# A change to a kernel

A Trainium2 kernel in Tile. Each change is traced through the code before it is run; then its result is given, and at the end why.

## The inputs

From the reference program:

~~~python
D_MODEL = 1024
BATCH = 1
SEQ = 256
DEPTH = 2
POOL_WINDOWS = (2, 4, 8, 16)
POOL_GROUP = 64
POOL_WIDTH = POOL_GROUP * len(POOL_WINDOWS)
ATTN_HEADS = 4
ATTN_HEAD_DIM = 64
ATTN_WIDTH = ATTN_HEADS * ATTN_HEAD_DIM
IDX_HEADS = 8
IDX_DIM = 64
TOPK_MAX = 256
Q_BLOCK = 128
HGRN_HEADS = 4
HGRN_EXPAND = 128
HGRN_HEAD_V = 128
HGRN_KW = HGRN_HEADS * HGRN_EXPAND
HGRN_VW = HGRN_HEADS * HGRN_HEAD_V
HGRN_CHUNK = 64
KEY_MAX = 1.0 - 1e-6
REL_BUCKETS = 32
REL_MAX_DIST = 128
D_FF = 2816
N_SUB = 3
DN_ALPHA = (2 * DEPTH) ** 0.25
DN_BETA = (8 * DEPTH) ** -0.25
LN_EPS = 1e-5
RMS_EPS = 1e-6
MIX_WIDTH = POOL_WIDTH + ATTN_WIDTH + HGRN_VW
MIX_IN_WIDTHS = (POOL_WIDTH, ATTN_WIDTH, ATTN_WIDTH, ATTN_WIDTH, IDX_HEADS * IDX_DIM, IDX_DIM, IDX_HEADS,
                 HGRN_KW, HGRN_KW, HGRN_VW, HGRN_VW, 3 * D_MODEL)
MIX_IN_WIDTH = sum(MIX_IN_WIDTHS)
MIX_SPLITS = tuple(int(s) for s in np.cumsum(MIX_IN_WIDTHS)[:-1])
GRID_W = 64
CTX_LEN = 256
N_ODD = DEPTH // 2
def setup_inputs(seed=0):
    out = dict(first_inputs(seed))
    for name, value in second_inputs(seed + 1).items():
        if name != "x":
            out[name + "_2"] = value
    return out
def setup_inputs(seed=0):
    import zlib
    import numpy as np
    out = dict(_drawn_inputs(seed))
    spreads = {}
    factors = {'b_ada': 4.404,
     'pool_scale': 8.0,
     'hgrn_lb': 8.0,
     'hgrn_norm_g': 8.0,
     'norm_ffn_g_2': 3.151,
     'ffn_conv_b_2': 7.749,
     'gla_ab_2': 8.0,
     'ml_conv_b_2': 8.0,
     'gla_norm_g_2': 7.296,
     'ml_norm_g_2': 4.635,
     'ssd_conv_b_2': 7.152,
     'ssd_d_2': 8.0,
     'ssd_norm_g_2': 3.626}
    for name, (base, spread) in spreads.items():
        noise = np.random.default_rng([zlib.crc32(name.encode()), seed]).standard_normal(out[name].shape)
        drawn = base * np.exp(spread * noise) if base else spread * noise
        out[name] = jnp.asarray(drawn.astype(out[name].dtype))
    for name, factor in factors.items():
        out[name] = (out[name] * factor).astype(out[name].dtype)
    return out
~~~

## The kernel

This version passes the check below. Parts that the changes do not touch are left out, as marked.

~~~python
import math
from contextlib import ExitStack
from itertools import chain, islice
import numpy as np
import concourse.bass as bass
import concourse.tile as tile
from concourse import mybir
from concourse._compat import with_exitstack
F32 = mybir.dt.float32
F32R = mybir.dt.float32r
U8 = mybir.dt.uint8
AF = mybir.ActivationFunctionType
OP = mybir.AluOpType
AX = mybir.AxisListType
T = 256
D = 1024
# ... lines 17 to 26 left out
EVEN_OFF = dict(gq=0, gk=256, gv=512, gg=1024, mq=1536, mk=2048, mv=2560, mo=3072, mg=3584)
MIX_OFF = dict(a=0, q=256, k=512, v=768, qi=1024, ki=1536, wi=1600, hq=1608, hf=2120, hi=2632, hg=3144, gates=3656)
def _consts():
# ... lines 30 to 32 left out
    parts = dict(
        ident=f(u == t), flip=f(u + t == 127), off4=0.25 * f(u != t),
# ... lines 35 to 44 left out
        same = (u // L) == (t // L)
# ... lines 46 to 53 left out
    offs = {k: i * 128 for i, k in enumerate(parts)}
    both = dict(ones=np.ones((128, 128), np.float32), cf=f(u <= t), sf=f(u > t), cb=f(u >= t), sb=f(u < t))
    lev = np.concatenate(levf + levb + list(both.values()), axis=1)
    boffs = {k: 1792 + i * 128 for i, k in enumerate(both)}
# ... lines 58 to 74 left out
_COLV = (
    ("c", 8), ("c_2", 8), ("c_ctx_2", 8), ("b_ada", 144), ("ln_g", 48), ("ln_b", 48), ("mod_b_2", 96),
# ... lines 77 to 93 left out
class _K:
    def __init__(self, ctx, tc, I, out, dbg=None):
        self.ctx, self.tc, self.nc, self.I, self.out, self.dbg = ctx, tc, tc.nc, I, out, dbg or {}
        en = ctx.enter_context
        self.cp = en(tc.tile_pool(name="consts", bufs=1))
        self.wraw = en(tc.tile_pool(name="wraw", bufs=3))
        self.wsp = en(tc.tile_pool(name="wsplit", bufs=3))
        self.st = en(tc.tile_pool(name="stream", bufs=1))
        self.pp = en(tc.tile_pool(name="psum", bufs=2, space=bass.MemoryType.PSUM))
        self.dram = en(tc.tile_pool(name="scratch", bufs=1, space=bass.MemoryType.DRAM))
        self.gp = None
# ... lines 105 to 111 stand in the diff
    def fill(self, units):
        self.credit += units
        while self.credit >= self.pace:
            self.credit -= self.pace
            next(self.filler, None)
# ... lines 117 to 130 left out
    def mm(self, out, lhsT, rhs, start=True, stop=True):
        self.nc.tensor.matmul(out, lhsT, rhs, start=start, stop=stop)
    def ps(self, shape, tag="mm"):
        return self.pp.tile(shape, F32, tag=tag, name=tag, bufs=dict(mm=2, acc=3, aux=2, gv=1)[tag])
    def tt(self, out, a, b, op, eng=None):
        (eng or self.nc.vector).tensor_tensor(out=out, in0=a, in1=b, op=op)
    def mul(self, out, a, b, eng=None):
        self.tt(out, a, b, OP.mult, eng)
    def add(self, out, a, b, eng=None):
        self.tt(out, a, b, OP.add, eng)
    def sub(self, out, a, b, eng=None):
        self.tt(out, a, b, OP.subtract, eng)
    def stt(self, out, a, s, b, op0, op1, **kw):
        self.nc.vector.scalar_tensor_tensor(out, a, s, b, op0=op0, op1=op1, **kw)
    def ts(self, out, a, s1, s2=None, op0=OP.mult, op1=OP.bypass, eng=None):
        if s2 is None:
            (eng or self.nc.vector).tensor_scalar(out, a, s1, None, op0=op0)
        else:
            (eng or self.nc.vector).tensor_scalar(out, a, s1, s2, op0=op0, op1=op1)
    def act(self, out, a, f=AF.Copy, **kw):
        self.nc.scalar.activation(out, a, f, **kw)
    def silu2(self, out, p, th):
        self.act(th, p, AF.Tanh, scale=0.5)
        self.stt(out, th, 1.0, p, OP.add, OP.mult)
# ... lines 155 to 157 left out
    def col(self, name, i, n=1):
        o = _COLO[name] + i
        return self.colv[:, o:o + n]
    def c(self, name):
        if name in _BOFF:
            return self.wr(name).bitcast(F32)
        o = _OFF[name]
        return self.small[:, o:o + 128]
    def wr(self, name):
        o = _BOFF[name]
        return self.lev[:, o:o + 128]
    def rows(self, pool, src, n, tag, bufs=1):
        t = pool.tile([128, n], F32, tag=tag, name=tag, bufs=bufs)
        self.nc.sync.dma_start(t, bass.AP(tensor=src.tensor, offset=src.offset, ap=[[0, 128], [1, n]]))
        return t
    def tmp(self, shape, tag="tof"):
        return self.st.tile(shape, F32, tag=tag, name=tag, bufs=2)
    def setup(self):
        nc, I, cp = self.nc, self.I, self.cp
        self.small = cp.tile([128, _SMALL.shape[1]], F32, name="small")
        self.ones1 = cp.tile([128, 1], F32, name="ones1")
        nc.vector.memset(self.ones1, 1.0)
        self.ident = self.c("ident")
        self.mhalf = cp.tile([128, 8], F32, name="mhalf")
        nc.vector.memset(self.mhalf, -0.5)
        self.colv = cp.tile([128, _NCOL], F32, name="colv")
        self.cond = cp.tile([128, 24], F32, name="cond")
        with self.tc.tile_pool(name="start", bufs=4) as self.sup:
            self.mods = {(l, j): [cp.tile([128, 8], F32, name=f"m{q}{l}{j}") for q in "AB"] for l in range(2) for j in range(3)}
            self.gates = {k: self.dram.tile([D], F32, name=f"gate{k[0]}{k[1]}") for k in self.mods}
            loads = self.start_loads()
            next(loads)
            raw = self.sup.tile([128, 1, 128], F32, tag="vraw", name="vraw", bufs=1)
            self.vectors(0, 1, raw, [nc.scalar, nc.sync],
                         lambda: nc.scalar.dma_start(self.small[:, :128], I["c_small"][:, :128]))
            self.run(loads)
            self.act(self.cond, self.col("c", 0, 24), AF.Silu)
            self.start_mod(*self.mods[0, 0])
        self.filler = self.all_mods()
    def more_setup(self, pool):
        nc, I, cp = self.nc, self.I, self.cp
        nb = -(-_NCOL // 128)
        raw = pool.tile([128, nb - 1, 128], F32, name="vraw")
        self.vectors(1, nb, raw, [nc.scalar])
        nc.sync.dma_start(self.small[:, 128:], I["c_small"][:, 128:])
        for n, k in (("hgrn_norm_g", 8), ("gla_norm_g_2", 4)):
            self.ts(self.col(n, 0, k), self.col(n, 0, k), 0.5)
# ... lines 205 to 210 left out
                raw = self.gp.tile([128, 1024], F32, tag="graw", name="craw", bufs=3)
                nc.sync.dma_start(raw[:, :m], src[:, o:o + m])
                nc.vector.tensor_copy(dst[:, o:o + m], raw[:, :m])
    def all_mods(self):
        second = self.second_mods()
        for k in self.mods:
# ... lines 217 to 223 stand in the diff
        nc = self.nc
        for name, size in _COLV:
            src, o, r = self.I[name], _COLO[name], 0
            while r < size:
                b, q = divmod(o + r, 128)
# ... lines 229 to 235 left out
        if loads is not None:
            loads()
        for b in range(b0, b1, 4):
            p = self.ps([128, 512], "aux")
            n = min(512, _NCOL - b * 128, (b1 - b) * 128)
            for o in range(0, n, 128):
                m = min(128, n - o)
                nc.tensor.transpose(p[:, o:o + m], raw[:m, b - b0 + o // 128], self.ident[:m, :m])
            nc.vector.tensor_copy(self.colv[:, b * 128:b * 128 + n], p[:, :n])
    def gemv(self, w, c0, conds):
        accs = [self.gp.tile([128, 512], F32, tag=f"acc{i}", name=f"acc{i}", bufs=1) for i in range(len(conds))]
        for k0 in range(0, KT, 2):
            raw = self.gp.tile([128, 2, 512], F32, tag="graw", name="graw", bufs=3)
            self.nc.sync.dma_start(raw, w[k0 * 128:(k0 + 2) * 128, c0:c0 + 512].rearrange("(a p) n -> p a n", p=128))
            for a in range(2):
                k = k0 + a
                for acc, cd in zip(accs, conds):
                    s = self.cond[:, cd + k:cd + k + 1]
                    if k == 0:
# ... lines 255 to 271 stand in the diff
        for h in range(2):
            for c in (1, 0):
                c0 = c * D + h * 512
                for k0 in range(0, KT, 4):
                    raw = self.sup.tile([128, 4, 512], F32, tag="sraw", name="sraw", bufs=8)
                    self.nc.sync.dma_start(raw, w[k0 * 128:(k0 + 4) * 128, c0:c0 + 512].rearrange("(a p) n -> p a n", p=128))
                    self.start += [(h, c, k0 + i, raw[:, i]) for i in range(4)]
                    yield
        self.x = self.st.tile([128, 2, D], F32, tag="r", name="r", bufs=1)
        self.nc.sync.dma_start(self.x, self.by_t(self.I["x"][0]))
    def start_mod(self, A, B):
        p = self.ps([128, 2, 8], "acc")
        for i, (h, c, k, raw) in enumerate(self.start):
# ... lines 285 to 289 left out
            elif k == 0:
                acc = self.sup.tile([128, 512], F32, tag="sacc", name="sacc", bufs=4)
                self.act(acc, raw, AF.Copy, scale=s)
            else:
                self.stt(acc, raw, s, acc, OP.mult, OP.add)
            if k == KT - 1:
                for j in range(4):
                    self.mm(o(j), acc[:, j * 128:(j + 1) * 128], self.ones1, False, i == len(self.start) - 1 and j == 3)
        for c, out, plus in ((1, A, 1.0), (0, B, 0.0)):
            self.stt(out, p[:, c], plus, self.col("b_ada", c * 8, 8), OP.add, OP.add)
# ... lines 300 to 306 stand in the diff
                self.nc.sync.dma_start(b, bias_src[:, s])
                self.add(b, b, p)
# ... lines 309 to 315 stand in the diff
        r = raw[:, :a * n].rearrange("p (a n) -> p a n", a=a)
        if prep is not None:
            prep(r)
        else:
            self.nc.sync.dma_start(r, src)
# ... lines 321 to 335 left out
    def kcols(self, w, c0, n):
        return w[:, c0:c0 + n].rearrange("(k p) n -> p k n", p=128)
# ... lines 338 to 340 left out
    def dense_T(self, hT, w, c0, n, evac, prep=None):
        for b in range(0, n, 256):
            m = min(256, n - b)
            r = self.load(self.kcols(w, c0 + b, m) if prep is None else None, (KT, m), prep)
            for i in range(0, m, 128):
# ... lines 346 to 348 left out
                evac((b + i) // 128, p)
                self.fill(1)
                yield
    def dense_rows(self, hT, w, c0, n, evac, prep=None):
        for b in range(0, n, 256):
            m = min(256, n - b)
            r = self.load(self.kcols(w, c0 + b, m) if prep is None else None, (KT, m), prep)
            ps = [self.ps([128, 256]) for _ in range(2)]
            for k0 in (0, 4):
                W = self.wsplit(r[:, k0:k0 + 4])
                for t in range(2):
                    s = slice(t * 128, t * 128 + 128)
# ... lines 361 to 364 left out
            for t in range(2):
                evac(b, m, t, ps[t][:, :m])
            self.fill(m / 128)
            yield
    def dense_out(self, stat, nk, w, evac, nt=2, both=False, tag="acc"):
# ... lines 370 to 372 left out
        tags = iter((tag, tag, "acc", "gv") * 2)
        acc = {}
        for kb, h in steps:
            m = min(4, nk - kb)
            if kb == 0:
                for t in range(nt):
                    acc[h, t] = self.ps([128, 512], next(tags))
                if nt == 2 and not both:
                    tags = iter((tag, tag))
# ... lines 382 to 384 left out
            for a, t in [(a, t) for t in range(nt) for a in range(m)] if last else [(a, t) for a in range(m) for t in range(nt)]:
                k = kb + a
                G = stat(k)
                s = slice(t * 128, t * 128 + 128)
# ... lines 389 to 391 left out
            if last:
                for t in range(nt):
                    evac(h, t, acc[h, t])
            yield
    def to_T(self, n, A, B, hT, full=None):
        for k0 in range(0, KT, 2):
            p = self.ps([128, 2, T], "aux")
            f = self.tmp([128, 2, T]) if full is None else full[:, k0:k0 + 2]
            for t in range(2):
                for k in (0, 1):
                    self.nc.tensor.transpose(p[:, k, t * 128:(t + 1) * 128],
                                             n[:, t, (k0 + k) * 128:(k0 + k + 1) * 128], self.ident)
            for k in (0, 1):
                a, b = A[:, k0 + k:k0 + k + 1], B[:, k0 + k:k0 + k + 1]
                if k:
                    self.ts(f[:, k], p[:, k], a, b, OP.mult, OP.add)
                else:
                    self.act(f[:, k], p[:, k], AF.Identity, scale=a, bias=b)
            self.split(hT.h[:, k0:k0 + 2], hT.l[:, k0:k0 + 2], f)
        return hT
    def rstd(self, out, var, eps):
        n = var.shape[-1]
        self.ts(out, var, eps, None, op0=OP.add)
# ... lines 415 to 417 left out
    def ffn(self, hT, w_in, w_out, post, tail, more):
        with self.tc.tile_pool(name="ffn", bufs=1) as fp:
            G = fp.tile([128, FT, T], F32R, name="gh")
            L = fp.tile([128, FT, T], F32R, name="gl")
            for j in range(0, FT, 2):
# ... lines 423 to 426 left out
                for i in range(2):
                    p = self.ps([128, 2, T])
                    m = slice(i * 128, i * 128 + 128)
                    for q, r in enumerate((rg, ru)):
# ... lines 431 to 439 left out
    def post_ln(self, i, x, Grow):
        r = self.st.tile([128, 2, D], F32, tag="r", name="r", bufs=1)
        stats = self.st.tile([128, 2, 2, 6], F32, tag="stats", name="stats", bufs=2)
        self.nc.sync.dma_start(r, x)
        G = self.rows(self.st, Grow, D, "G")
        for t in range(2):
            self.ts(r[:, t], r[:, t], ALPHA)
        def evac(h, t, acc):
            s = slice(h * 512, h * 512 + 512)
            u = self.tmp([128, 512])
            self.mul(u, acc, G[:, s])
            self.add(r[:, t, s], r[:, t, s], u)
            self.nc.vector.bn_stats(stats[:, t, h, :], r[:, t, s])
        def finish():
            mv = self.st.tile([128, 2, 4], F32, tag="mv", name="mv", bufs=2)
            for t in range(2):
                self.nc.vector.bn_aggr(mv[:, t, 0:2], stats[:, t])
                self.rstd(mv[:, t, 2:3], mv[:, t, 1:2], 1e-5)
                self.stt(mv[:, t, 3:4], mv[:, t, 0:1], -1.0, mv[:, t, 2:3], OP.mult, OP.mult)
                s = slice(0, 512)
                self.act(r[:, t, s], r[:, t, s], AF.Identity, scale=mv[:, t, 2:3], bias=mv[:, t, 3:4])
                s = slice(512, D)
                self.ts(r[:, t, s], r[:, t, s], mv[:, t, 2:3], mv[:, t, 3:4], OP.mult, OP.add)
            xn = self.dram.tile([128, 2, D], F32, name=f"xn{i}")
            def out(eng=self.nc.gpsimd):
                for h in range(2):
                    s = slice(h * 512, h * 512 + 512)
                    gb = self.st.tile([128, 2, 512], F32, tag="G", name="lngb", bufs=1)
                    for j, v in enumerate(("ln_g", "ln_b")):
                        src = self.I[v][i // 3, i % 3, s]
                        self.nc.sync.dma_start(gb[:, j], bass.AP(tensor=src.tensor, offset=src.offset, ap=[[0, 128], [1, 512]]))
                    for t in range(2):
                        self.mul(r[:, t, s], r[:, t, s], gb[:, 0], eng)
                        self.add(r[:, t, s], r[:, t, s], gb[:, 1], eng)
                        if i < 5:
                            self.nc.sync.dma_start(xn[:, t, s], r[:, t, s])
            return r, xn, out
        return evac, finish
    def first_mod(self, l, j):
        A, B = self.mods[l, j]
        w, i = self.I["w_ada"][l], l * 3 + j
        for c, out, plus in ((1, A, 1.0), (0, B, 0.0)):
            yield from self.gemv_cols(w, (j * 3 + c) * D, [0], self.col("b_ada", l * 72 + (j * 3 + c) * 8, 8), [out], plus)
        u = self.gp.tile([128, 8], F32, tag="mu", name="mu", bufs=1)
        self.mul(u, A, self.col("ln_b", i * 8 - 8, 8))
        self.add(B, B, u)
        self.mul(A, A, self.col("ln_g", i * 8 - 8, 8))
    def first_gate(self, l, j):
        c = (j * 3 + 2) * D
        yield from self.gemv_rows(self.I["w_ada"][l], c, [0], self.I["b_ada"][l:l + 1, c:c + D], [self.gates[l, j]], 0.5, 0.5)
    def first_block(self, n):
        self.cur = (self.x, self.by_t(self.I["x"][0]), None)
        with self.tc.tile_pool(name="first", bufs=1) as self.fbp:
            self.operand(0)
            for i in range(n):
                self.sub_block(i, self.hT, i + 1 < n)
    def operand(self, i, hT=None):
        self.hT = self.pair(self.fbp, KT, T, "hT") if hT is None else hT
        self.to_T(self.cur[0], *self.mods[divmod(i, 3)], self.hT)
    def sub_block(self, i, hT, nxt, before=None):
        I = self.I
        l, j = divmod(i, 3)
        n, x, out = self.cur
        if i:
            out()
            self.dump(f"x{(i - 1) // 3}{(i - 1) % 3}", x)
        st = {}
        def post():
            if before is not None:
                before()
            evac, st["f"] = self.post_ln(i, x, self.gates[l, j])
            return evac
        def tail(pool):
            self.cur = st["f"]()
            if nxt:
                self.operand(i + 1)
            if i in PARKED:
                self.run(self.park(PARKED.index(i), pool))
        def more(pool):
# ... lines 519 to 530 left out
    def mix_setup(self):
        nc, I = self.nc, self.I
# ... lines 533 to 541 left out
        d = self.dram.tile([4, 384], F32, name="relrow")
        nc.sync.dma_start(d, row[:4, :384])
        hank = self.st.tile([128, 4, T], F32, tag="G", name="hank", bufs=1)
# ... lines 545 to 549 left out
        e = self.st.tile([128, 2, 512], F32, tag="G", name="lbe", bufs=1)
# ... lines 551 to 561 left out
        self.ts(self.omlb, m, -1.0, 1.0, OP.mult, OP.add)
    def mixer(self, l, hT, post, tail, more):
        I = self.I
        w = I["mix_w_in"][l]
        sgd = self.dram.tile([128, 24, T], F32, name=f"sg{l}")
        with self.tc.tile_pool(name="mix", bufs=1) as mp:
            YH = mp.tile([128, KT, T], F32R, name="yh")
            YL = mp.tile([128, KT, T], F32R, name="yl")
            with self.tc.tile_pool(name="mixin", bufs=1) as hp:
# ... lines 571 to 575 left out
            with self.tc.tile_pool(name="merge", bufs=1) as gp:
                self.merge(l, gp, YH, YL, sgd, post, more)
                tail(gp)
    def mixer_rest(self, l, h, hT, w, hp, YH, YL, sgd):
        h["sil"] = sil = hp.tile([128, 2, 512], F32, tag="key", name="hsil", bufs=1)
        yield from self.dense_rows(hT, w, MIX_OFF["hg"], 512,
                                   lambda b, m, t, p: self.silu2(sil[:, t, b:b + m], p, self.tmp([128, T], "g")))
        yield from self.pool_mix(l, hT, w, hp, YH, YL)
        def ev(i, p):
            if i % 2 == 0:
                self.sgt = hp.tile([128, 2, T], F32, tag="sgt", name="sgt", bufs=1)
            self.act(self.sgt[:, i % 2], p, AF.Tanh, scale=0.5)
            if i % 2:
                self.nc.sync.dma_start(sgd[:, i - 1:i + 1], self.sgt)
        yield from self.dense_T(hT, w, MIX_OFF["gates"], 3 * D, ev)
    def merge(self, l, gp, YH, YL, sgd, post, more):
        I = self.I
# ... lines 593 to 595 left out
        for b in range(4):
# ... lines 597 to 602 left out
            for i in range(2):
# ... lines 604 to 611 left out
                self.stt(s, sg[:, 0, i], 1.0, p2, OP.add, OP.mult)
                self.stt(f, sg[:, 1:3, i], 1.0, p, OP.add, OP.mult)
# ... lines 614 to 621 left out
    def zmul(self, Z, i, L, left, right, eng=None):
        for z, x in zip(self.halves(Z[:, :, i, :], L), (self.halves(left, L)[0], self.halves(right, L)[1])):
            self.mul(z, z, x, eng)
    def level_scores(self, Z, S, d, kv, qv, pr=slice(0, 128), twice=False, tag="acc"):
        for b in range(2):
            lv = LEVELS[4 * b:4 * b + 4]
            p = self.ps([128, 4, 2, 64], tag)
            for a, L in enumerate(lv):
# ... lines 630 to 646 left out
    def hgrn_in(self, l, hT, w, hp):
# ... lines 648 to 651 left out
        def ev_f(b, m, t, p):
            s = slice(b, b + m)
            self.act(key[:, t, s], p, AF.Sigmoid, scale=-1.0)
# ... lines 655 to 657 left out
        for t in range(2):
            f = self.tmp([128, 512])
            self.ts(f, key[:, t], 1.0 - 1e-6, None, OP.min)
# ... lines 661 to 688 left out
                    p = self.ps([128, 512], "acc")
# ... lines 690 to 711 left out
            p = self.ps([128, 128], "acc")
            self.mm(p, Z[:, 0, 7], Z[:, 1, 7])
            self.act(S[:, 2], p)
            po = self.ps([128, 2, 128], "acc")
# ... lines 716 to 723 left out
    def head_norm(self, p, mult, eps=1e-6):
        n, d = p.shape[1], p.shape[2]
        ss = self.st.tile([128, 8], F32, tag="hss", name="hss", bufs=2)
        for h in range(n):
            junk = self.st.tile([128, d], F32, tag="junk", name="junk", bufs=2)
            self.act(junk, p[:, h], AF.Square, accum_out=ss[:, h:h + 1])
        self.ts(ss[:, :n], ss[:, :n], 1.0 / d, None)
        self.rstd(ss[:, :n], ss[:, :n], eps)
        self.mul(mult, mult, ss[:, :n, None].to_broadcast([128, n, d]))
        self.mul(mult, mult, p)
    def rows_to_T(self, y, gains, out, tag="aux"):
        for j, g in enumerate(gains):
            p = self.ps([128, T], tag)
            for t in range(2):
                self.nc.tensor.transpose(p[:, t * 128:(t + 1) * 128], y[:, t, j * 128:(j + 1) * 128], self.ident)
            f = out(j)
            self.ts(f, p, g)
# ... lines 741 to 753 left out
    def attention(self, a, hT, w, ap, YH, YL):
# ... lines 755 to 757 left out
        half = lambda a: slice(a * 64, a * 64 + 64)
        idx_scale = (64 ** -0.5) * (8 ** -0.5)
        scs = {}
        for t in (1, 0):
            n = 128 * (t + 1)
            tok = slice(t * 128, t * 128 + 128)
            sc = scs[t] = ap.tile([128, T], F32, tag="sc", name="sc", bufs=2)
            for h in range(0, 8, 4):
# ... lines 766 to 771 left out
                for hh in range(h, h + 4):
                    s = wi[:, t, hh:hh + 1]
                    x = rl[hh % 2][:, (hh - h) // 2, :n]
                    if hh == 0:
                        self.ts(sc[:, :n], x, s)
                    else:
                        self.stt(sc[:, :n], x, s, sc[:, :n], OP.mult, OP.add)
                yield
            self.ts(sc[:, :n], sc[:, :n], idx_scale)
# ... lines 781 to 787 left out
            self.ts(sc[:, :n], sc[:, :n], LOWEST, None, OP.is_equal)
            self.ts(sc[:, :n], sc[:, :n], 1.0, BIG, OP.subtract, OP.mult)
# ... lines 790 to 792 left out
        yield from self.dense_T(hT, w, MIX_OFF["q"], 512, lambda i, p: self.act(qk[:, i], p))
        yield from self.dense_rows(hT, w, MIX_OFF["v"], 256, lambda b, m, t, p: self.act(v[:, t, b:b + m], p))
        for t in (1, 0):
            n = 128 * (t + 1)
            tok = slice(t * 128, t * 128 + 128)
            sc = scs[t]
            lg = ap.tile([128, 4, T], F32, tag="lg", name="lg", bufs=1)
            for a in range(2):
# ... lines 801 to 803 left out
                self.stt(lg[:, a:4:2, :n], p[:, :, :n], 64 ** -0.5, self.relb[:, a:4:2, T - n:], OP.mult, OP.add)
# ... lines 805 to 807 left out
            for h in range(4):
                self.act(lg[:, h, :n], lg[:, h, :n], AF.Exp, bias=mx[:, 0, h:h + 1], accum_out=mx[:, 1, h:h + 1])
            nc.vector.reciprocal(mx[:, 2], mx[:, 1])
            for h in range(4):
                self.ts(lg[:, h, :n], lg[:, h, :n], mx[:, 2, h:h + 1])
            yield
            yb = self.ps([128, 2, 128], "aux")
            for h in range(4):
                p = self.ps([128, T], "aux")
                pt = ap.tile([128, T], F32, tag="pt", name="pt", bufs=2)
                for s in range(t + 1):
                    nc.tensor.transpose(p[:, s * 128:(s + 1) * 128], lg[:, h, s * 128:(s + 1) * 128], self.ident)
# ... lines 820 to 826 left out
    def pool_mix(self, l, hT, w, ap, YH, YL):
        nc, I = self.nc, self.I
        a = ap.tile([128, 2, T], F32, name="pa")
        yield from self.dense_rows(hT, w, MIX_OFF["a"], 256, lambda b, m, t, p: self.act(a[:, t, b:b + m], p))
# ... lines 831 to 835 left out
        for j in range(2):
# ... lines 837 to 839 left out
            for g in range(2):
                o = slice(g * 64, g * 64 + 64)
                gs = slice((2 * j + g) * 64, (2 * j + g) * 64 + 64)
# ... lines 843 to 850 left out
            self.ts(f2, p2, self.col("pool_scale", l * 2 + j))
            self.split(YH[:, j], YL[:, j], f2)
            yield
    def second_mods(self):
        I = self.I
        self.mods2, self.gates2 = {}, {}
        for layer in range(2):
            w = I["mod_w_2"][layer]
            for j, (c, g) in enumerate(((0, "norm_mix_g_2"), (3, "norm_ffn_g_2"))):
                ns = 1 if layer and j else 2
                M = self.cp.tile([128, 2, 2, 8], F32, name=f"mod2{layer}{j}")
                for q, cc, plus in ((0, c + 1, 1.0), (1, c, 0.0)):
                    yield from self.gemv_cols(w, cc * D, [8, 16][:ns], self.col("mod_b_2", layer * 48 + cc * 8, 8),
                                              [M[:, s, q] for s in range(ns)], plus)
                for s in range(ns):
                    self.mul(M[:, s, 0], M[:, s, 0], self.col(g, layer * 8, 8))
                    self.mods2[layer, j, s] = (M[:, s, 0], M[:, s, 1])
                cc = c + 2
                ns = 1 if layer else 2
                rows = [self.dram.tile([D], F32, name=f"gates2{layer}{j}{s}") for s in range(ns)]
                for s in range(ns):
                    self.gates2[layer, j, s] = rows[s]
                yield from self.gemv_rows(w, cc * D, [8, 16][:ns], I["mod_b_2"][layer:layer + 1, cc * D:(cc + 1) * D], rows)
    def square_sum(self, x, ss):
        junk = self.tmp([128, x.shape[-1]])
        self.act(junk, x, AF.Square, accum_out=ss)
    def square_sums(self, x):
        ss = self.st.tile([128, 2, 2], F32, tag="rss", name="rss", bufs=4)
        for t in range(2):
            for h in range(2):
                self.square_sum(x[:, t, h * 512:(h + 1) * 512], ss[:, t, h:h + 1])
        return ss
    def rms_rows(self, x, ss, n):
        v = self.st.tile([128, 2], F32, tag="rsd", name="rsd", bufs=4)
        self.add(v, ss[:, :, 0], ss[:, :, 1])
        self.ts(v, v, 1.0 / D, None)
        self.rstd(v, v, 1e-6)
        for t in range(2):
            self.act(n[:, t, :512], x[:, t, :512], AF.Copy, scale=v[:, t:t + 1])
            self.ts(n[:, t, 512:], x[:, t, 512:], v[:, t:t + 1])
    def gated(self, r, G, ss=None):
        def evac(h, t, acc):
            s = slice(h * 512, h * 512 + 512)
# ... lines 894 to 896 left out
            if ss is not None:
                self.square_sum(r[:, t, s], ss[:, t, h:h + 1])
        return evac
    def softlog(self, out, z):
        a = self.tmp([128, z.shape[-1]])
        self.stt(a, z, -1.0, z, OP.mult, OP.min)
        self.act(a, a, AF.Exp)
        self.act(a, a, AF.Ln, bias=1.0)
        self.stt(out, z, 0.0, a, OP.min, OP.subtract)
    def conv3(self, p, wname, w0, stride, bname, bi, out, pool):
# ... lines 907 to 909 left out
        self.act(out, p, AF.Identity, scale=self.col(wname, w0 + stride), bias=self.col(bname, bi))
        self.act(u, p)
        self.stt(v(out)[:, :, 1:], v(u)[:, :, :T - 1], self.col(wname, w0), v(out)[:, :, 1:], OP.mult, OP.add)
        self.stt(v(out)[:, :, :T - 1], v(u)[:, :, 1:], self.col(wname, w0 + 2 * stride), v(out)[:, :, :T - 1], OP.mult, OP.add)
        self.silu2(out, out, u)
    def gla_in(self, o, hT, s, gp, ep):
        nc, I = self.nc, self.I
        w = I["even_w_in_2"][0]
        r1T = self.tmp([128, T], "silu")
        one = self.st.tile([128, 1], F32, tag="hss", name="one", bufs=2)
# ... lines 920 to 924 left out
        self.add(one, self.ident[:, 16:17], self.ident[:, 48:49])
        yield from self.dense_T(hT, w, 0, 80, lambda i, p: self.act(r1T[:80], p[:80], AF.Identity, bias=one[:80]), prep=prep)
        o["gates"] = gates = ep.tile([128, 2, 16], F32, tag="mgates", name="mgates", bufs=2)
        gb = self.rows(gp, I["ml_gate_b_2"][0], 16, "gateb")
        p = self.ps([128, 2, 16])
        for t in range(2):
            nc.tensor.transpose(p[:, t], r1T[64:80, t * 128:(t + 1) * 128], self.ident[64:80, 64:80])
        self.add(gates, p, gb[:, None, :].to_broadcast([128, 2, 16]))
        o["qT"] = qT = gp.tile([128, 2, T], F32, tag="gq", name="gq", bufs=1)
        o["kT"] = kT = gp.tile([128, 2, T], F32, tag="gk", name="gk", bufs=1)
        vs = self.sp.tile([128, 2, D], F32, tag="big", name="gvsil", bufs=1)
        o["v"], o["sil"] = v, sil = vs[:, :, 0:512], vs[:, :, 512:D]
        def ev(i, p):
            if i < 2:
                self.act(qT[:, i], p, AF.Copy, scale=64 ** -0.5)
            else:
                self.act(kT[:, i - 2], p)
        yield from self.dense_T(hT, w, EVEN_OFF["gq"], 512, ev)
        yield from self.dense_rows(hT, w, EVEN_OFF["gv"], 512, lambda b, m, t, p: self.act(v[:, t, b:b + m], p))
# ... lines 944 to 949 left out
        for t in range(2):
# ... lines 951 to 956 left out
            self.ts(la, la, 1.0 / 16.0)
            self.split(lah[:, t], lal[:, t], la)
        yield
        yield from self.dense_rows(hT, w, EVEN_OFF["gg"], 512,
                                   lambda b, m, t, p: self.silu2(sil[:, t, b:b + m], p, self.tmp([128, T], "g")))
    def gla(self, o, s, gp, Y):
# ... lines 963 to 965 left out
        for j in range(2):
# ... lines 967 to 971 left out
            for qc, kc, d in dirs:
                Z = gp.tile([128, 2, 8, 128], F32, tag="gz", name="gz", bufs=1)
                cs = slice(d * 256 + j * 128, d * 256 + j * 128 + 128)
                for t in range(2):
                    late = t == (1 - d)
                    mm2 = lambda p, c, tt, a, b: (self.mm(p, lah[:, tt, cs], c, a, False),
                                                  self.mm(p, lal[:, tt, cs], c, False, b))
                    p = self.ps([128, 512], "acc")
                    mm2(p, self.lev[:, d * 896:d * 896 + 512], t, True, True)
                    self.act(Z[:, t, 0:4].rearrange("p a b -> p (a b)"), p, AF.Exp)
                    p = self.ps([128, 512], "acc")
                    mm2(p[:, :384], self.lev[:, d * 896 + 512:(d + 1) * 896], t, True, True)
                    mm2(p[:, 384:], self.wr(qc if late else kc), t, True, True)
                    self.act(Z[:, t, 4:8].rearrange("p a b -> p (a b)"), p, AF.Exp)
                    p = self.ps([128, 128], "acc")
                    other = (not late) if s else late
# ... lines 988 to 993 left out
                for i, L in enumerate(LEVELS):
# ... lines 995 to 999 left out
                for e in range(2):
                    pr = slice(e * 64, e * 64 + 64)
                    self.level_scores(Z, S[:, e, 0:4:3], d, kv, qv, pr, True)
                    p = self.ps([128, 128], "acc")
# ... lines 1004 to 1006 left out
                if s:
                    ke = gp.tile([128, 2, 128], F32, tag="ke", name="ke", bufs=1)
                    p = self.ps([128, 2, 128], "acc")
                    for t in range(2):
                        nc.tensor.transpose(p[:, t], ZF[:, d, t], self.ident)
                    nc.vector.tensor_copy(ke, p)
                    p = self.ps([128, 256], "acc")
# ... lines 1014 to 1017 left out
            for e in range(2):
                pr = slice(e * 64, e * 64 + 64)
                h = 2 * j + e
                hv = slice(h * 128, h * 128 + 128)
                po = self.ps([128, 2, 128], "acc")
# ... lines 1023 to 1045 left out
        nc, I = self.nc, self.I
# ... lines 1047 to 1063 left out
    def mlstm(self, o, s, ep, Y, big):
        nc = self.nc
        qT, kT, v1, gates = (o[k] for k in ("mq", "mk", "v1", "gates"))
# ... lines 1067 to 1080 left out
        rows = []
# ... lines 1082 to 1158 left out
                pn = self.ps([128, 2, 130], "gv")
# ... lines 1160 to 1166 left out
                    pi = self.ps([128, 2, 130], "gv")
# ... lines 1168 to 1236 left out
    def even(self, xc):
        nc, I = self.nc, self.I
        hc, hl = self.hc, self.hl
        with self.tc.tile_pool(name="even", bufs=1) as ep:
# ... lines 1241 to 1244 left out
            with self.tc.tile_pool(name="gla", bufs=1) as gp:
# ... lines 1246 to 1259 left out
                def evac(h, t, acc):
# ... lines 1261 to 1273 left out
            with self.tc.tile_pool(name="late", bufs=1) as lp:
# ... lines 1275 to 1293 left out
    def conv_ffn(self, layer, ss, xc=None):
        nc, I = self.nc, self.I
        w = I["ffn_w_up_2"][layer]
        cw = lambda dy, dx, i: self.col("ffn_conv_w_2", layer * 396 + (dy * 3 + dx) * 44 + i)
        ns = 1 if xc is None else 2
        r, hT = self.r, self.hl if ns == 1 else self.hT
        out_ss = self.st.tile([128, 2, 2], F32, tag="rss", name="rss", bufs=4)
        with self.tc.tile_pool(name="cffn", bufs=1) as fp:
# ... lines 1302 to 1366 left out
        nc, I = self.nc, self.I
# ... lines 1368 to 1401 left out
            p2 = self.ps([128, 4, 128], "gv")
# ... lines 1403 to 1409 left out
        p = self.ps([128, 4, 128], "gv")
# ... lines 1411 to 1414 left out
    def odd_group(self, o, g, K, gp, Y, big):
# ... lines 1416 to 1421 left out
        st = {}
        for d in range(2):
# ... lines 1424 to 1428 left out
            st[d, d] = gp.tile([128, 512], F32, tag=f"sc{d}", name=f"sc{d}", bufs=1)
# ... lines 1430 to 1443 left out
        for t in range(2):
            tok = slice(t * 128, t * 128 + 128)
# ... lines 1446 to 1450 left out
            self.stt(cbm, p, 0.25, self.ident, OP.mult, OP.mult, accum_out=cbd)
            self.mul(cbm, p, self.c("off4"))
            self.add(coef, dt[:, t, hs(0)], dt[:, t, hs(1)])
            self.stt(coef, coef, cbd, K["dsk"][:, g * 8:g * 8 + 8], OP.mult, OP.add)
            py = self.ps([128, 512], big)
            for hq in range(2):
                h0 = g * 8 + hq * 4
                pe = self.ps([128, 512], "aux")
                for d, (cc, sc) in enumerate((("cf", "sf"), ("cb", "sb"))):
                    for i, a in enumerate(K["dAr"]):
                        R = gp.tile([128, 4, 128], F32R, tag="oR", name="oR", bufs=4)
                        self.mul(R, self.c(cc)[:, None, :].to_broadcast([128, 4, 128]),
# ... lines 1463 to 1473 left out
                for a in range(4):
                    c0 = (hq * 4 + a) * 64
                    self.mm(py[:, c0:c0 + 64], E[:, a], x[:, t, c0:c0 + 64])
# ... lines 1477 to 1480 left out
            for d in range(2):
                pi = self.ps([128, 512], big)
                self.mm(pi, CT[:, tok], st[d, t])
# ... lines 1484 to 1489 left out
            self.ts(ss, ss, 1.0 / 512, None)
            self.rstd(ss, ss, 4e-6)
            self.ts(z[:, t], z[:, t], ss)
            yield
        for _ in self.rows_to_T(z, [self.col("ssd_norm_g_2", g * 4 + k) for k in range(4)], lambda k: Y[:, g * 4 + k], "aux"):
            yield
    def odd(self):
        nc, I = self.nc, self.I
        hT = self.hT
        with self.tc.tile_pool(name="odd", bufs=1) as gp:
# ... lines 1500 to 1511 left out
            K["dsk"] = self.rows(gp, I["ssd_d_2"][0], 32, "dsk")
            K["wendc"], K["wend"], K["ecum"], K["etot"] = wendc, wend, ecum, etot = (
                t_("wendc"), t_("wend"), t_("ecum"), t_("etot"))
            for t in range(2):
                p = self.ps([128, 64], "aux")
                for d in range(2):
                    q = slice(d * 32, d * 32 + 32)
# ... lines 1519 to 1523 left out
                self.stt(wendc[:, t], wendc[:, t], 0.25, dtc[:, t], OP.mult, OP.mult)
                p = self.ps([128, 3, 64], "aux")
                for d in range(2):
                    q = slice(d * 32, d * 32 + 32)
                    for i, c in enumerate((("cf", "sf"), ("cb", "sb"))[d] + ("ones",)):
# ... lines 1529 to 1532 left out
                self.stt(wend[:, t], wend[:, t], 0.25, dt[:, t], OP.mult, OP.mult)
# ... lines 1534 to 1540 left out
            G = self.rows(self.st, self.gates2[1, 0, 0], D, "G")
            ss = self.st.tile([128, 2, 2], F32, tag="rss", name="rss", bufs=4)
# ... lines 1543 to 1545 left out
            self.weave((self.odd_group(o, 3, K, gp, Y, "mm"), 14), (islice(out, 5), 5))
# ... lines 1547 to 1549 left out
    def second_block(self, r=None):
        xc = self.dram.tile([128, 2, D], F32, name="xc")
        with self.tc.tile_pool(name="second", bufs=1) as self.sp:
            with self.tc.tile_pool(name="evenT", bufs=1) as self.hp:
                self.hl = self.pair(self.hp, KT, T, "hl")
                if r is None:
# ... lines 1556 to 1567 left out
            with self.tc.tile_pool(name="restT", bufs=1) as hp:
                self.hT = self.pair(hp, KT, 2 * T, "hT")
                self.hl, self.hc = self.hT.tokens(slice(0, T)), self.hT.tokens(slice(T, 2 * T))
                self.context(xc, css, self.mods2[0, 1, 1])
                self.layers(xc, ss)
    def layers(self, xc, ss):
# ... lines 1574 to 1580 left out
        G = self.rows(self.st, self.I["final_norm_g_2"], D, "G")
        self.rms_rows(r, ss, r)
        for h in range(2):
            s = slice(h * 512, h * 512 + 512)
            for t in range(2):
                self.mul(r[:, t, s], r[:, t, s], G[:, s])
                self.nc.sync.dma_start(self.by_t(self.out[0])[:, t, s], r[:, t, s])
@with_exitstack
def _body(ctx, tc, I, out, dbg=None):
    k = _K(ctx, tc, I, out, dbg)
    with tc.tile_pool(name="gemv", bufs=2) as k.gp:
        k.setup()
        k.first_block(5)
        k.run(k.filler)
    k.second_block()
_INS = (
    "x", "c", "w_ada", "b_ada", "ln_g", "ln_b", "ffn_w_in", "ffn_w_out", "mix_w_in", "pool_w", "pool_scale", "rel_bias",
    "hgrn_lb", "hgrn_norm_g", "w_branch", "w_out", "c_2", "ctx_2", "c_ctx_2", "mod_w_2", "mod_b_2", "norm_mix_g_2",
    "norm_ffn_g_2", "final_norm_g_2", "ffn_w_up_2", "ffn_conv_w_2", "ffn_conv_b_2", "ffn_w_down_2", "even_w_in_2",
    "gla_a1_2", "gla_a2_2", "gla_ab_2", "ml_conv_w_2", "ml_conv_b_2", "ml_gate_b_2", "gla_norm_g_2", "ml_norm_g_2",
    "even_w_out_2", "ssd_w_in_2", "ssd_conv_w_2", "ssd_conv_b_2", "ssd_dt_bias_2", "ssd_a_log_2", "ssd_d_2",
    "ssd_norm_g_2", "ssd_w_out_2",
)
def kernel(**inputs):
    import concourse.bacc as _bacc
    from concourse.bass_utils import run_bass_kernel_spmd as _run
    nc = _bacc.Bacc("TRN2", target_bir_lowering=False, num_devices=1)
    arrays, I = {}, {}
# ... lines 1609 to 1611 left out
        I[name] = nc.dram_tensor(f"in_{name}_dram", a.shape, mybir.dt.from_np(a.dtype), kind="ExternalInput").ap()
    out = nc.dram_tensor("out_0_dram", (1, T, D), F32, kind="ExternalOutput").ap()
# ... lines 1614 to 1617 left out
~~~

## The check

Each version is built for the chip and then run in the instruction-level simulator with its race detector on. The run must end, and the outputs must be finite and agree with the reference within bounds. A version can fail by a data race, a semaphore race, a deadlock, NaN or inf, wrong values, a read of memory that it has not written, or a refusal by the build. The simulator fills memory that was never written with NaN and refuses most reads of bytes that still belong to an earlier tile. Tile gives a tile its slot at its first write; tiles of one tag take their slots in the order in which the code first writes them, while other ready work may be reordered; a deadlock over slots is found when the kernel is built.

## Change 1, to the kernel above

~~~diff
--- before.py
+++ after.py
@@ -105,7 +105,7 @@
         self.nsplit = 0
         self.lo_pool = 4
         self.direct = 3
-        self.filler, self.credit, self.pace = iter(()), 0, 6
+        self.filler, self.credit, self.pace = iter(()), 0, 1.5
     def dump(self, name, ap):
         if name in self.dbg:
             self.nc.gpsimd.dma_start(self.dbg[name], ap)
@@ -217,7 +217,7 @@
             if k != (0, 0):
                 yield from self.first_mod(*k)
             if k == (1, 0):
-                yield from islice(second, 5)
+                yield from islice(second, 17)
             yield from self.first_gate(*k)
         yield from second
     def vectors(self, b0, b1, raw, engs, loads=None):
@@ -255,17 +255,17 @@
                         self.ts(acc, raw[:, a], s)
                     else:
                         self.stt(acc, raw[:, a], s, acc, OP.mult, OP.add)
+            yield
         return accs
     def gemv_cols(self, w, c0, conds, bias, outs, plus=0.0):
         for h in range(2):
             s = slice(h * 4, h * 4 + 4)
-            accs = self.gemv(w, c0 + h * 512, conds)
+            accs = yield from self.gemv(w, c0 + h * 512, conds)
             p = self.ps([128, 2, 4], "gv")
             for i, (acc, out) in enumerate(zip(accs, outs)):
                 for k in range(4):
                     self.mm(p[:, i, k:k + 1], acc[:, k * 128:(k + 1) * 128], self.ones1)
                 self.stt(out[:, s], p[:, i], plus, bias[:, s], OP.add, OP.add)
-            yield
     def start_loads(self):
         self.start = []
         w = self.I["w_ada"][0]
@@ -300,7 +300,8 @@
     def gemv_rows(self, w, c0, conds, bias_src, outs, scale=1.0, plus=0.0):
         for h in range(2):
             s = slice(h * 512, h * 512 + 512)
-            for acc, out in zip(self.gemv(w, c0 + h * 512, conds), outs):
+            accs = yield from self.gemv(w, c0 + h * 512, conds)
+            for acc, out in zip(accs, outs):
                 p = self.ps([1, 512], "gv")
                 self.mm(p, self.ones1, acc)
                 b = self.gp.tile([1, 512], F32, tag="brow", name="brow", bufs=1)
@@ -309,7 +310,6 @@
                 if scale != 1.0 or plus:
                     self.ts(b, b, scale, plus, OP.mult, OP.add)
                 self.nc.sync.dma_start(out[s], b)
-            yield
     def load(self, src, shape, prep=None):
         a, n = shape
         raw = self.wraw.tile([128, 2048], F32, tag="raw", name="raw")
~~~

### Trace

1. The hunks in order.
- `pace` 6 to 1.5: `fill` advances the filler four times as often.
- `islice(second, 5)` to `islice(second, 17)`: how much of `second_mods` is traced before `first_gate(1, 0)`.
- `yield` added in `gemv` after each `k0` trip: tags `graw` (bufs 3), `acc0`, `acc1` (bufs 1).
- `gemv_cols`: `yield from self.gemv`, trailing `yield` removed: PSUM tag `gv` (bufs 1), `mods`, `M`.
- `gemv_rows`: the same change: `gv`, `brow`, DRAM `gates`, `gates2`.

2. Yield count. `KT` is defined in left-out lines; `hT` over D = 1024 and `cond` slices of 8 give KT = 8. `range(0, KT, 2)` gives 4 yields per half, formerly 1. The epilogue of a half (`p = self.ps(..., "gv")`, the matmuls, the `stt` into `out`) now follows the half's fourth yield, so it is traced at the next `next`.

3. Does each writer still precede its reader in trace order? Let U be the credit given to `fill`. Old steps: floor(U/6). New steps: floor(U/1.5). Credits are 1, 2 or `m / 128`; subtracting 1.5 is exact in floating point.
- Old: half n complete at step n, U = 6n.
- New: half n complete at step 4n+1, U = 6n+1.5, before the islice.
- Old `first_mod` tail (`self.add(B, B, u)`, `self.mul(A, A, ...)`) ran at step n+1, U = 6n+6. New: it runs in step 4n+1, U = 6n+1.5, earlier.

4. Schedule by halves. gate(0,0): 1-2; mod(0,1): 3-6; gate(0,1): 7-8; mod(0,2): 9-12; gate(0,2): 13-14; mod(1,0): 15-18; then the islice.
- Old islice: 5 halves (19-23), so gate(1,0) completes at half 25, U = 150.
- New islice: 17 steps, four halves plus one trip. Steps 1-72 cover halves 1-18, steps 73-89 the islice, steps 90-97 gate(1,0), its epilogue in step 98, U = 147.
- Everything after the islice is therefore earlier than before: the mods earlier still, gates by 3 credits.
- Before the islice the gates are 1.5 credits later: gate(0,0) at U = 13.5 against 12, gate(0,1) 49.5 against 48, gate(0,2) 85.5 against 84. Each gate is read in `post_ln` by `self.rows(self.st, Grow, D, "G")`. Mod(0,1) needed U = 42 by the `tail` of sub-block 0, close after its `post`, and mod(0,2) U = 78 by the tail of sub-block 1, so those gates have wide margin unless many fills lie between `post` and `tail`. The fill calls in `ffn` are left out.

5. The islice cut. `second_mods` layer 0, j 0: two `gemv_cols` calls with `conds = [8, 16]`, 16 yields. Step 17 of the islice runs the last epilogue, the `self.mul(M[:, s, 0], ...)`, then enters `gemv_rows`, then `gemv`: it allocates `accs` with tags `acc0`, `acc1`, traces `k0 = 0` (`self.ts(acc, raw[:, 0], s)` at k = 0, `stt` at k = 1) and yields. In the old code the fifth yield stood after a whole half, with both accumulators read out by `self.mm(p, self.ones1, acc)`. Now the generator is suspended with `acc0` and `acc1` written but unfinished.

6. What runs next? `yield from self.first_gate(1, 0)` calls `gemv`, which allocates a new tile `tag="acc0"`, `bufs=1`. Call the suspended tile X and the new one Y.
- X is first written in step 89 and holds the only slot. Its release depends on all its accessors: the `stt` for k = 2..7 and the final matmul, traced only at `yield from second`, after gate(1,2).
- Y's first write waits for that release.

7. Can the scheduler pull X's remaining work forward? X's `stt` at k = 2 reads a `graw` tile traced after all `graw` tiles of gate(1,0), mod(1,1), gate(1,1), mod(1,2), gate(1,2). Tiles of one tag are first written in code order.
- gate(1,0) `k0 = 0, 2, 4` take the three `graw` slots once X's first raw is freed.
- Their only readers are `ts`/`stt` into Y, which has no slot.
- gate(1,0) `k0 = 6` never gets a slot, so neither does X's next raw.
- Cycle: Y waits on X's release, X waits on a `graw` slot, the slots wait on Y. X's epilogue is also behind gate(1,0)'s `gv` and `brow` tiles, which need Y. A count of 16 would also cut before an epilogue; no line closes this cut.

8. Remaining places. `gv` is allocated and evacuated within one step in both callers, with no yield between, so no PSUM tile spans main-line work. `more_setup` uses `graw` tiles that are written and read at once. No new operand, shape or space appears. `k.run(k.filler)` drains the rest, so `mods2` and `gates2` are filled.

9. Weighing. A late gate read is only possible and rests on left-out fill counts with apparent margin. The slot cycle on `acc0` and `graw` holds on every schedule, and a slot deadlock is found when the kernel is built. The forecast is a deadlock reported at build.

Verdict before the run: it deadlocks (chance of passing: 4 in 100).

### Result

The version deadlocked.

~~~text
DeadlockException: Deadlock detected!
Tile brow_6257 (needed by I-6258, InstDMACopy from kernel.py::308) is waiting for a slot of tag 'brow' (without tag= or offset=, a tile's tag is its name) of pool 'gemv' (bufs=1); all of that tag's slots are held by brow_6040.
Tile acc0_5735 (needed by I-5738, InstTensorScalarPtr from kernel.py::147) is waiting for a slot of tag 'acc0' (without tag= or offset=, a tile's tag is its name) of pool 'gemv' (bufs=1); all of that tag's slots are held by acc0_5727.
Tile graw_6034 (needed by I-6035, InstDMACopy from kernel.py::249) is waiting for a slot of tag 'graw' (without tag= or offset=, a tile's tag is its name) of pool 'gemv' (bufs=3); all of that tag's slots are held by graw_5736, graw_5896, graw_5963.
Tile acc_10204 (needed by I-10218, InstMatmult from kernel.py::132) is waiting for a slot of tag 'acc' (without tag= or offset=, a tile's tag is its name) of pool 'psum' (bufs=3); all of that tag's slots are held by acc_10203, acc_9932, acc_9933.
Tile wh_10251 (needed by I-10253, InstActivation from kernel.py::151) is waiting for a slot of tag 'wh' (without tag= or offset=, a tile's tag is its name) of pool 'wsplit' (bufs=3); all of that tag's slots are held by wh_10207, wh_10211, wh_10247.
Tile raw_10386 (needed by I-10387, InstDMACopy from kernel.py::320) is waiting for a slot of tag 'raw' (without tag= or offset=, a tile's tag is its name) of pool 'wraw' (bufs=3); all of that tag's slots are held by raw_10245, raw_10291, raw_10346.
If the tiles on a line above must be live at the same time, raise bufs= for their tag or give some of them another tag.
  line 1614, in kernel: with tile.TileContext(nc) as tc:
~~~

## Trying a fix

Steps 6 and 7 found this. X is acc0_5727 and Y is acc0_5735; graw_5736, graw_5896 and graw_5963 are the three held slots, graw_6034 is the `k0 = 6` load, and brow_6257 waits downstream on brow_6040. The fix tried here is to end the islice after an epilogue, which no count now allows.

~~~diff
--- before.py
+++ after.py
@@ -218,5 +218,5 @@
                 yield from self.first_mod(*k)
             if k == (1, 0):
-                yield from islice(second, 17)
+                yield from islice(second, 20)
             yield from self.first_gate(*k)
         yield from second
@@ -256,5 +256,6 @@
                     else:
                         self.stt(acc, raw[:, a], s, acc, OP.mult, OP.add)
-            yield
+            if k0 < KT - 2:
+                yield
         return accs
     def gemv_cols(self, w, c0, conds, bias, outs, plus=0.0):
@@ -267,4 +268,5 @@
                     self.mm(p[:, i, k:k + 1], acc[:, k * 128:(k + 1) * 128], self.ones1)
                 self.stt(out[:, s], p[:, i], plus, bias[:, s], OP.add, OP.add)
+            yield
     def start_loads(self):
         self.start = []
@@ -311,4 +313,5 @@
                     self.ts(b, b, scale, plus, OP.mult, OP.add)
                 self.nc.sync.dma_start(out[s], b)
+            yield
     def load(self, src, shape, prep=None):
         a, n = shape
~~~

Each half yields after three trips and once after its epilogue. Twenty steps are five whole halves, so `second` is suspended with no accumulator pending. Half n ends at U = 6n, as in the passing kernel, so gates and `gv` use return to their old points. The trips are still spread at `pace` 1.5. The remaining risk is an unfinished accumulator beside left-out code, and `first_mod` tails 4.5 credits earlier; both look small. Chance of passing: 91 in 100.

The patched version passed the check.

The pass confirms that stopping `second` after whole halves clears the deadlock; the patched version was not run on a chip. It cures the fault and keeps the finer `pace`; each epilogue moves from the step of the next half's first trip into the step of its own half's last trip. "Which no count now allows" is too strong: `second_mods` would yield 96 times, and a larger count would exhaust it after its last epilogue. No hunk was tested alone.

## Why change 1 failed

The deciding rule is the check's own: tiles of one tag are first written in code order. With `bufs=1`, a later tile also waits until every accessor of the earlier one is done. A generator left with such a tile unfinished therefore deadlocks where its remaining work needs a slot that stands in order behind work of the waiting tile, as X's next `graw` did. To leave it only after the last reader of its tile has been traced avoids this. The original kernel shared `acc0` between the same generators and was protected by yielding only after the matmuls had read the accumulators and the results had been written out.

On a chip. The build stops while the instructions are being ordered, so no program exists and nothing reaches a chip.

The trace in hindsight. Steps 5 to 7 decided it and hold. Step 2 inferred KT = 8 from left-out lines, and the margin for gate reads in step 4 rested on left-out `fill` calls. The later gate writes were never tested: the first build stopped before the simulator could run, and the patched version completes each half at U = 6n again. The count of 16 was not tested by a run either. In step 4, "Everything after the islice is therefore earlier than before" is too broad: of what `yield from second` still traces, the cut half would complete at U = 223.5 against 138, and the next half, which writes `gates2` rows, at 229.5 against 228.

To carry over. When a `yield` moves to where a tagged tile is unfinished, recount where each `islice` or interleave suspends the generator. Check whether other generators then take that tag beyond its `bufs`, and whether the suspended tile's remaining accessors need slots that stand behind the waiting tile.
